# A change to a kernel

A Trainium2 kernel in raw Bass. Each change is traced through the code before it is run; then its result is given, and at the end why.

## The inputs

From the reference program:

~~~python
D_MODEL = 1024
BATCH = 1
SEQ = 256
DEPTH = 1
DEC_BATCH = 8
DEC_SEQ = 8
PAST_LEN = 2048
PAGE_SIZE = 128
MIX_WIDTH = D_MODEL
ATTN_WIDTH = MIX_WIDTH // 2
CONV_CH = MIX_WIDTH - ATTN_WIDTH
N_HEADS = 8
HEAD_DIM = ATTN_WIDTH // N_HEADS
MOBA_BLOCK = 256
MOBA_TOPK = 3
Q_CHUNK = 32
CONV_K = 31
GN_GROUPS = 8
D_FF = ((8 * D_MODEL // 3 + 255) // 256) * 256
DEEPNORM_ALPHA = (2.0 * DEPTH) ** 0.25
DEEPNORM_BETA = (8.0 * DEPTH) ** -0.25
LN_EPS = 1e-5
NEG_INF = -1e30
kernel_name = 'hymba_moba_conformer_macaron_decoder_step'
_drawn_inputs = setup_inputs
def setup_inputs(seed: int = 0) -> dict:
    key = jax.random.key(seed)
    ks = jax.random.split(key, 32)
    n_pages = PAST_LEN // PAGE_SIZE
    n_pool = (DEC_BATCH * n_pages * 5) // 4
    f32 = jnp.float32
    def nrm(k, shape, s):
        return jax.random.normal(k, shape, f32) * s
    w_in = nrm(ks[8], (DEPTH, D_MODEL, 3 * ATTN_WIDTH + 2 * CONV_CH), D_MODEL ** -0.5)
    w_in = w_in.at[:, :, 2 * ATTN_WIDTH:3 * ATTN_WIDTH].multiply(DEEPNORM_BETA)
    page_table = jax.random.permutation(ks[5], n_pool)[:DEC_BATCH * n_pages].reshape(DEC_BATCH, n_pages).astype(jnp.int32)
    return {
        'x_prompt': nrm(ks[0], (BATCH, SEQ, D_MODEL), 1.0),
        'x_sample': nrm(ks[1], (DEC_BATCH, DEC_SEQ, D_MODEL), 1.0),
        'cache_k': nrm(ks[2], (DEPTH, n_pool, N_HEADS, PAGE_SIZE, HEAD_DIM), 1.0),
        'cache_v': nrm(ks[3], (DEPTH, n_pool, N_HEADS, PAGE_SIZE, HEAD_DIM), 1.0),
        'state_conv': nrm(ks[4], (DEPTH, DEC_BATCH, CONV_K - 1, CONV_CH), 1.0),
        'page_table': page_table,
        'c_prompt': nrm(ks[6], (BATCH, D_MODEL), 1.0),
        'c_sample': nrm(ks[7], (DEC_BATCH, D_MODEL), 1.0),
        'w_ada': nrm(ks[9], (DEPTH, D_MODEL, 9 * D_MODEL), D_MODEL ** -0.5),
        'b_ada': nrm(ks[10], (DEPTH, 9 * D_MODEL), 0.02),
        'ffn1_wg': nrm(ks[11], (DEPTH, D_MODEL, D_FF), D_MODEL ** -0.5),
        'ffn1_wu': nrm(ks[12], (DEPTH, D_MODEL, D_FF), D_MODEL ** -0.5),
        'ffn1_wd': nrm(ks[13], (DEPTH, D_FF, D_MODEL), D_FF ** -0.5 * DEEPNORM_BETA),
        'w_in': w_in,
        'w_dw': nrm(ks[14], (DEPTH, CONV_K, CONV_CH), CONV_K ** -0.5),
        'b_dw': nrm(ks[15], (DEPTH, CONV_CH), 0.02),
        'gn_g': 1.0 + nrm(ks[16], (DEPTH, CONV_CH), 0.05),
        'gn_b': nrm(ks[17], (DEPTH, CONV_CH), 0.02),
        'beta_attn': 1.0 + nrm(ks[18], (DEPTH, ATTN_WIDTH), 0.05),
        'beta_conv': 1.0 + nrm(ks[19], (DEPTH, CONV_CH), 0.05),
        'w_out': nrm(ks[20], (DEPTH, MIX_WIDTH, D_MODEL), MIX_WIDTH ** -0.5 * DEEPNORM_BETA),
        'ffn2_wg': nrm(ks[21], (DEPTH, D_MODEL, D_FF), D_MODEL ** -0.5),
        'ffn2_wu': nrm(ks[22], (DEPTH, D_MODEL, D_FF), D_MODEL ** -0.5),
        'ffn2_wd': nrm(ks[23], (DEPTH, D_FF, D_MODEL), D_FF ** -0.5 * DEEPNORM_BETA),
        'ln_g': 1.0 + nrm(ks[24], (DEPTH, 3, D_MODEL), 0.05),
        'ln_b': nrm(ks[25], (DEPTH, 3, D_MODEL), 0.02),
    }
def setup_inputs(seed=0):
    import zlib
    import numpy as np
    out = dict(_drawn_inputs(seed))
    spreads = {}
    factors = {'b_dw': 8.0, 'gn_g': 7.606, 'gn_b': 22.089, 'beta_attn': 64.0, 'beta_conv': 8.0}
    for name, (base, spread) in spreads.items():
        noise = np.random.default_rng([zlib.crc32(name.encode()), seed]).standard_normal(out[name].shape)
        drawn = base * np.exp(spread * noise) if base else spread * noise
        out[name] = __import__('jax').numpy.asarray(drawn.astype(out[name].dtype))
    for name, factor in factors.items():
        out[name] = (out[name] * factor).astype(out[name].dtype)
    return out
~~~

## The kernel

This version passes the check below. Parts that the changes do not touch are left out, as marked.

~~~python
from contextlib import ExitStack
import numpy as np
import concourse.bass as bass
from concourse import mybir
F32 = mybir.dt.float32
F32R = mybir.dt.float32r
I32 = mybir.dt.int32
U32 = mybir.dt.uint32
ALU = mybir.AluOpType
ACT = mybir.ActivationFunctionType
AX = mybir.AxisListType.X
AXY = mybir.AxisListType.XY
P = 128
D = 1024
NCH = D // P
SEQ = 256
DB, DT = 8, 8
NS = DB * DT
T = SEQ + NS
NH, HD = 8, 64
AW = NH * HD
NHP = AW // P
CC = 512
NCC = CC // P
# ... lines 25 to 35 left out
UC = 256
RING = 4
UMAX = NCH * UC
CB = ST + SEQ + DB * (ST + DT)
SB = ST + DT
QG = 32
C_ID, C_SEL, C_LN, C_GN, C_REL = 0, P, P + 16, 2 * P + 16, 3 * P + 16
C_POS = C_REL + 3 * P
C_OWN = C_POS + 4 * P
C_IOTA = C_OWN + 120
C_RC = C_IOTA + 8
C_M = C_RC + 8
C_EPS = C_M + 1
# ... lines 49 to 55 stand in the diff
    c[:, C_ID:C_ID + P] = np.eye(P)
    c[:, C_LN:C_LN + P] = 1.0 / D
    c[:, C_GN:C_GN + P] = (p[:, None] // 64 == p[None, :] // 64) / 64.0
    for at, q0, keys in ((0, 0, P), (P, P, 2 * P)):
        rel = np.arange(keys)[None, :] - (q0 + p[:, None])
        c[:, C_REL + at:C_REL + at + keys] = np.where(rel <= 0, rel, -3e34)
    for r in range(9):
        c[r::QG, C_SEL + r] = 1.0
    col = np.arange(P)
    wide = np.arange(4 * P)
# ... lines 66 to 68 left out
    key = np.arange(120) - 56
    ok = (key[None, :] >= 0) & (key[None, :] <= t[:, None]) & (r[:, None] == h[:, None] % 2)
    c[:, C_OWN:C_OWN + 120] = np.where(ok, m[:, None] * (key[None, :] - t[:, None]), NEG)
    c[:, C_IOTA:C_IOTA + 8] = np.arange(8)[None, :]
    c[:, C_RC:C_RC + 8] = m[:, None] * (BLK * np.arange(8)[None, :] - PAST + (r - t)[:, None])
    c[:, C_M] = m
    c[:, C_EPS] = EPS
    c[:, C_SUM:C_SUM + P] = (h[:, None] == h[None, :]) & (t[:, None] == t[None, :])
    c[:, C_SWAP:C_SWAP + P] = (h[:, None] == h[None, :]) & (t[:, None] == t[None, :]) & (r[:, None] != r[None, :])
    for e in range(2):
# ... lines 79 to 84 stand in the diff
KVN, KV_RING = 64, 8
ADAN = 9 * D // UC
ADA_DN = ADAN - 6
FOLD = 32
ADA_ORDER = [0, 4, 1, 5, 2, 6, 3, 7]
# ... lines 90 to 94 left out
def down_size(u):
    return DN_CHUNKS[u % 3] * UC
# ... lines 97 to 106 left out
def head_turned(slot):
    return head_scored(slot - 2)
def head_done(slot):
    return head_scored(slot - 3)
MIX_ORDER = [4, 5, 6, 7, 0, 1, 2, 3]
# ... lines 112 to 118 stand in the diff
    return max((n for n in range(kvi) if kv_slot(n) == kv_slot(kvi)), default=None)
def keys_at(j, k):
    return (0, 8, 24, 40)[j] + k
def values_at(j, k):
    return (16, 32, 48, 56)[j] + k
def kv_chunk(kvi):
    for j in range(4):
        if 0 <= kvi - keys_at(j, 0) < 8:
            return "k", j, kvi - keys_at(j, 0)
        if 0 <= kvi - values_at(j, 0) < 8:
            return "v", j, kvi - values_at(j, 0)
SLOTS = 2
def slot_w(phase, u):
    if phase[0] == WIN[0]:
        return u % 3
    if phase[0] == WOUT[0]:
# ... lines 135 to 146 left out
def build(nc, i, o):
    es = ExitStack()
    with es:
        def sb(name, shape, dt=F32, stack=es):
            return stack.enter_context(nc.sbuf_tensor(name, shape, dt))
        def sem(name):
            return es.enter_context(nc.semaphore(name))
        bank = es.enter_context(nc.psum_tensor("bank", [P, 8, 512], F32))
        con = sb("con", [P, C_N])
        xT = sb("xT", [P, NCH, T])
        yT = sb("yT", [P, NCH, T])
        mh = sb("mh", [P, NCH, T], F32R)
        with ExitStack() as scope:
            s_even = sb("s_even", [P, NCH * T], F32, scope)
        ml = sb("ml", [P, NCH, T], F32R)
# ... lines 162 to 172 left out
        par2 = sb("par2", [P, 20])
        dwT = sb("dwT", [P, TAPS * NCC])
        fold_g = sb("fold_g", [P, 2, NCH, 9])
        fold_b = sb("fold_b", [P, 2, NCH, 9])
        cT = sb("cT", [P, NCH, QG])
        pages = sb("pages", [1, DB * NPG], I32)
        tmp = sb("tmp", [P, 4, T])
        rows = sb("rows", [P, 2, UC])
        with ExitStack() as scope:
            hh = sb("hh", [P, NF, T], F32R, scope)
            hl = sb("hl", [P, NF, T], F32R, scope)
# ... lines 184 to 188 left out
        with ExitStack() as scope:
            uT = sb("uT", [P, 12, T], F32, scope)
            cbuf = sb("cbuf", [P, NCC, CB], F32, scope)
            s_odd = sb("s_odd", [P, 2, PAST // 2 + NS], F32, scope)
            pT = sb("pT", [P, 2 * NBLK * P], F32, scope)
# ... lines 194 to 200 stand in the diff
            gate = sb("gate", [P, 2, 8], F32, scope)
            gmax = sb("gmax", [P, 2, 8], F32, scope)
            gidx = sb("gidx", [P, 2, 8], U32, scope)
            gidf = sb("gidf", [P, 2, 8], F32, scope)
            hit = sb("hit", [P, 2, 8, 3], F32, scope)
            ebase = sb("ebase", [P, 2, 8], F32, scope)
            bmax = sb("bmax", [P, 2, 2, 9], F32, scope)
            nmax = sb("nmax", [P, 2], F32, scope)
            ebias = sb("ebias", [P, 2], F32, scope)
            rt = sb("rt", [P, 2], F32, scope)
            ri = sb("ri", [P, 2, 2], F32, scope)
            ps_ = sb("ps_", [P, 3, 3 * P], F32, scope)
# ... lines 213 to 218 stand in the diff
        ksam = sflat[0:NS, 768:768 + AW]
        cout = sflat[0:ST, 1280:1280 + CC]
        ppT = pT[:, 0:768].rearrange("p (a c) -> p a c", a=2)
        ktok = pT[:, 1024:2048].rearrange("p (g c) -> p g c", g=2)
        csam = tmp[:, :, :].rearrange("p a t -> p (a t)")[0:NS, 2 * T:2 * T + CC]
        def squares(q):
            return tmp[:, 2 * q:2 * q + 2, :] if q < 2 else uT[:, 4 + 2 * q:6 + 2 * q, :]
        gsam = rows[:, 0, :].rearrange("p (c k) -> p c k", c=NCC)
# ... lines 227 to 230 left out
        def landed(phase, u):
            return araw[:, u, :] if phase is WOUT and u < 2 else raw[:, (phase[1] + u) % RING, :]
        def kv_raw(kvi):
            k = kv_slot(kvi)
            return raw[:, k, :] if k < RING else (araw, kvw)[k // 2 - 2][:, k % 2, :]
# ... lines 236 to 241 left out
        gnones = con[:, C_GN:C_GN + P]
        ld_c, c_t, ld_ident = sem("ld_c"), sem("c_t"), sem("ld_ident")
        ld_con, ld_par, ld_x, ld_pages, ld_state = sem("ld_con"), sem("ld_par"), sem("ld_x"), sem("ld_pages"), sem("ld_state")
        raw_in = [sem(f"raw_in{k}") for k in range(RING)]
        kv_in = [sem(f"kv_in{k}") for k in range(KV_RING)]
        w_hi, w_lo, w_used, ada_used = sem("w_hi"), sem("w_lo"), sem("w_used"), sem("ada_used")
        ada_in = [sem("ada_in0"), sem("ada_in1")]
        wo_in = [sem("wo_in0"), sem("wo_in1")]
        par_t, x_t, c_zero, c_silu, par_ready, x_in = (sem(n) for n in ("par_t", "x_t", "c_zero", "c_silu", "par_ready", "x_in"))
        ada_row, ada_t, ada_out = (sem(n) for n in ("ada_row", "ada_t", "ada_out"))
        m_ready, mh_ready, ml_ready, ax_ready, y_ready = (sem(n) for n in ("m_ready", "mh_ready", "ml_ready", "ax_ready", "y_ready"))
        mean_ready, yc_ready, sq_ready, sqsum_ready, var_ready, std_ready, xn_ready, x_ready = (
            sem(n) for n in ("mean_ready", "yc_ready", "sq_ready", "sqsum_ready", "var_ready", "std_ready", "xn_ready", "x_ready"))
        g_ready = [sem("g_ready1"), sem("g_ready2")]
        silu_ready = [sem("silu_ready1"), sem("silu_ready2")]
        u_ready = [sem("u_ready1"), sem("u_ready2")]
        h_ready = [sem("h_ready1"), sem("h_ready2")]
        hh_ready = [sem("hh_ready1"), sem("hh_ready2")]
        hl_ready = [sem("hl_ready1"), sem("hl_ready2")]
        n_ready = sem("n_ready")
        dve_step, act_step, pool_step = sem("dve_step"), sem("act_step"), sem("pool_step")
        win_mm, sig_ready, glu_ready, u_out = (sem(n) for n in ("win_mm", "sig_ready", "glu_ready", "u_out"))
        tok_t, tok_out, st_t, st_in, gl_t, gl_out = (sem(n) for n in ("tok_t", "tok_out", "st_t", "st_in", "gl_t", "gl_out"))
        pad_ready, conv_ready = sem("pad_ready"), sem("conv_ready")
        ps_mm, ps_ready, pmax_ready, pexp, pp_ready, pp_t, pp_out, pv_mm, pv_out = (
            sem(n) for n in ("ps_mm", "ps_ready", "pmax_ready", "pexp", "pp_ready", "pp_t", "pp_out", "pv_mm", "pv_out"))
        q_zero, q_ready = sem("q_zero"), sem("q_ready")
        gs_copy, gsum_ready, gate_mm, nmax_ready, swap_mm, rsum_mm, ri_ready = (
            sem(n) for n in ("gs_copy", "gsum_ready", "gate_mm", "nmax_ready", "swap_mm", "rsum_mm", "ri_ready"))
        kt_ready, kt_low, kt_high, k_used, s_evac, own_ready, eb_ready, ex_ready, pt_ready, pt_evac, v_used, av_evac = (
            sem(n) for n in ("kt_ready", "kt_low", "kt_high", "k_used", "s_evac", "own_ready", "eb_ready", "ex_ready",
                             "pt_ready", "pt_evac", "v_used", "av_evac"))
        acc_ready, acc_evac, at_mm = sem("acc_ready"), sem("acc_evac"), sem("at_mm")
# ... lines 275 to 280 stand in the diff
        stored_early, stored_conv = sem("stored_early"), sem("stored_conv")
        N_EARLY = 2 + DB + 1
        X_AT = 1
        def mod_chunks(u):
            return range(u - 2, u) if u and u % 2 == 0 else ()
# ... lines 286 to 301 left out
        def load_pages(eng, cache, kvi, page, xs=range(4)):
            slot = kv_raw(kvi)
            for x in xs:
                src = i["cache_" + cache][0][bass.ds(page[2 * x], 1)]
                if cache == "k":
                    eng.dma_start(slot[:, 512 * x:512 * x + 512], src.rearrange("a h (g r) d -> (a h g) (r d)", r=8)).then_inc(kv_in[kv_slot(kvi)], 16)
                else:
                    eng.dma_start(slot[x:P:4, :].rearrange("p (h f) -> p h f", h=NH),
                                  src.rearrange("a h (g r) d -> g (a h) (r d)", r=4)).then_inc(kv_in[kv_slot(kvi)], 16)
        @block.sync
        def _(sp):
            sp.dma_start(con[:, 0:C_LN], i["consts"][:, 0:C_LN]).then_inc(ld_ident, 16)
            def slot_of(phase, u):
                return (phase[1] + u) % RING
            def load(phase, u, src, size, wait):
                if wait is not None:
                    sp.wait_ge(*wait)
                k = slot_of(phase, u)
                sp.dma_start(raw[:, k, 0:size].rearrange("p (k c) -> p k c", c=UC), src).then_inc(raw_in[k], 16)
# ... lines 321 to 324 left out
            def cols(w, c):
                return w[0].rearrange("(k p) c -> p k c", p=P)[:, :, c]
            def load_ada(a, a_):
                if a_ >= ADA0 + 2:
                    sp.wait_ge(ada_used, a - 1)
                sp.dma_start(araw[:, a_ % 2, :].rearrange("p (k c) -> p k c", c=UC), cols(i["w_ada"], bass.ds(UC * a, UC))).then_inc(ada_in[a_ % 2], 16)
            for u in range(ADA0):
                if u >= RING:
                    sp.wait_ge(ada_used, u - RING + 1)
                sp.dma_start(raw[:, u % RING, :].rearrange("p (k c) -> p k c", c=UC),
                             cols(i["w_ada"], slice(UC * ADA_ORDER[u], UC * ADA_ORDER[u] + UC))).then_inc(raw_in[u % RING], 16)
# ... lines 336 to 356 left out
            sp.dma_start(con[:, C_LN:C_N], i["consts"][:, C_LN:C_N]).then_inc(ld_con, 16)
# ... lines 358 to 374 left out
            def store_conv():
                sp.wait_ge(gl_out, 2)
                for b in range(DB):
                    sp.dma_start(o["conv_sample_new"][0, b, ST - DT:ST, :], csam[DT * b:DT * b + DT, :]).then_inc(stored_conv, 16)
# ... lines 379 to 384 left out
            for kvi in range(KVN):
# ... lines 386 to 388 left out
                before = kv_before(kvi)
                if before is not None:
                    cache_b, jb, kb = kv_chunk(before)
                    sp.wait_ge(*((kt_ready, 2 * (8 * jb + kb + 1)) if cache_b == "k" else (v_used, 8 * jb + kb + 1)))
                elif kvi < RING:
                    sp.wait_ge(w_lo, WIN[0] + WIN[2] - RING + kvi + 1)
                else:
                    sp.wait_ge(w_used, WIN[0] + (9, 9, 10, 8)[kvi - RING])
                load_pages(sp, cache, kvi, numbers[8 * (k % 4 // 2) + k % 2:], range(3 if cache == "v" and j < 3 else 4))
                if kvi == KV_RING + 3:
                    store_keys()
                if kvi == 4 * KV_RING:
                    store_conv()
                if kvi == KVN - RING - 1:
                    for u in range(2):
# ... lines 404 to 410 stand in the diff
            for n in range(6):
                half, tt = n // 3, n % 3
                w = P if tt < 2 else NS
                c = slice(512 * half, 512 * half + 512)
                sp.wait_ge(out_row, n + 1)
                dst = o["y_prompt"][0, P * tt:P * tt + P, c] if tt < 2 else o["y_sample"].rearrange("b t f -> (b t) f")[:, c]
                sp.dma_start(dst, yrow[0:w, tt, c]).then_inc(stored, 16)
            sp.wait_ge(stored, 16 * (1 + 6 + 2 + DB))
            sp.wait_ge(stored_conv, 16 * DB)
            sp.wait_ge(stored_early, 16 * N_EARLY)
        @block.gpsimd
        def _(pool):
            def y_sums(n):
                for q in range(1, NCH - 1):
# ... lines 425 to 427 left out
                    pool.tensor_tensor(tmp[:, 3, :], yT[:, 0, :] if q == 1 else tmp[:, 3, :], yT[:, q, :], ALU.add).then_inc(ysum_step, 1)
            def scale_x(n):
                pool.wait_ge(*((h_ready[0], 2) if n == 0 else (x_ready, 8 * n)))
                pool.tensor_scalar(xT[:, :, :], xT[:, :, :], ALPHA, None, ALU.mult).then_inc(ax_ready, 1)
# ... lines 432 to 436 left out
            pool.dma_start(prow[0:TAPS * NCC, 2, :], i["w_dw"].rearrange("o k (r f) -> (o k r) f", f=P)).then_inc(ld_par, 16)
# ... lines 438 to 457 left out
            steps = 0
            for c in range(1, NCC):
# ... lines 460 to 462 left out
                for k in range(TAPS):
# ... lines 464 to 467 left out
                    pool.tensor_scalar(to[:, SEQ:T].rearrange("p (b t) -> p b t", b=DB), sam[:, :, k:k + DT], w, *more).then_inc(pool_step, 1)
                    steps += 1
                    if k:
                        pool.wait_ge(pool_step, steps)
# ... lines 472 to 479 left out
        def _(act):
            def hi(phase, u, size=NCH * UC, more=0):
                k = (phase[1] + u) % RING
                if phase is WOUT and u < 2:
                    act.wait_ge(wo_in[u], 16)
                else:
                    act.wait_ge(raw_in[k], raw_count(phase, u) + 16 // RING * more)
                n = slot_before(phase, u) + 1
                if n > 0:
                    act.wait_ge(w_used, n + more)
                if phase is WIN and u == 2:
                    act.wait_ge(ada_used, ADAN)
                if phase is WOUT and u < 2:
                    act.wait_ge(k_used, 32)
                if phase is WOUT and u == 2:
                    act.wait_ge(w_lo, WOUT[0] + 1)
                act.copy(wh(slot_w(phase, u))[:, 0:size], landed(phase, u)[:, 0:size]).then_inc(w_hi, 1)
# ... lines 497 to 503 left out
            def ada_rows(a, a_, b=4):
# ... lines 505 to 507 left out
                act.copy(rows[:, a_ % 2, :], bank[:, b + a_ % 2, 0:UC]).then_inc(ada_row, 1)
            def split_m(u):
                for n in mod_chunks(u):
                    act.wait_ge(m_ready, n + 1)
                    act.copy(mh[:, n, :], yT[:, n, :]).then_inc(mh_ready, 1)
# ... lines 513 to 525 left out
            def up(ffn, phase, down):
                gr, sr, hr, hhr = g_ready[ffn], silu_ready[ffn], h_ready[ffn], hh_ready[ffn]
                def body(pair, pair_):
# ... lines 529 to 534 left out
                    for cc in range(2):
# ... lines 536 to 541 left out
                        act.activation(tmp[:, cc, :], bank[:, cc, 0:T], ACT.Silu).then_inc(sr, 1)
# ... lines 543 to 546 left out
                    for cc in range(2):
                        act.wait_ge(hr, 2 * pair + cc + 1)
                        act.copy(hh[:, bass.ds(2 * pair + cc, 1), :].rearrange("p a t -> p (a t)"), tmp[:, 2 + cc, :]).then_inc(hhr, 1)
# ... lines 550 to 552 left out
            def down(phase, nxt):
                for u in range(phase[2]):
# ... lines 555 to 558 left out
                    elif nxt is not None:
                        hi(nxt, u + SLOTS - phase[2])
            def norm(n):
                for q in range(4):
                    act.wait_ge(yc_ready, 4 * n + q + 1)
                    act.activation(squares(q), yT[:, 2 * q:2 * q + 2, :], ACT.Square).then_inc(sq_ready, 1)
                act.wait_ge(var_ready, n + 1)
# ... lines 566 to 572 stand in the diff
                                   bias=par1[:, 96 + 8 * n + q:97 + 8 * n + q]).then_inc(x_ready, 1)
            up(0, UP1, DN1)
            down(DN1, WIN)
            hi(WIN, 2)
            norm(0)
            def tokens_out(e):
# ... lines 579 to 581 left out
                act.copy(tok[:, :, f:f + 256], bank[:, 4, :].rearrange("p (g c) -> p g c", g=2)).then_inc(tok_out, 1)
                act.wait_ge(tok_t, 2 * e + 2)
                act.copy(sam[:, f:f + 256], bank[0:NS, 5, 0:256]).then_inc(tok_out, 1)
            def queries_spread():
                act.wait_ge(u_out, 12)
                act.wait_ge(q_zero, 2)
                for e in range(2):
                    act.copy(qo[64 * e:64 * e + 64, :, :, 24 * e:24 * e + DT].rearrange("p b m t -> p m b t"),
                             uT[64 * e:64 * e + 64, 0:NHP, SEQ:T].rearrange("p m (b t) -> p m b t", b=DB))
                for r in range(2):
                    for e in range(2):
                        at = 16 * e + 8 * r
# ... lines 594 to 596 left out
            def glu_rows():
                act.wait_ge(gl_t, 1)
                act.copy(cout, bank[0:ST, 6, :]).then_inc(gl_out, 1)
                act.wait_ge(gl_t, 2)
                act.copy(csam, bank[0:NS, 7, :]).then_inc(gl_out, 1)
# ... lines 602 to 607 left out
            def prompt_turned(h):
# ... lines 609 to 611 left out
                act.copy(ppT[:, h % 2, :], bank[:, 7, 0:384]).then_inc(pp_out, 1)
            def prompt_out(m):
                act.wait_ge(pv_mm, 2 * m + 2)
                act.copy(yT[:, m, 0:SEQ], bank[:, 5, 256:512]).then_inc(pv_out, 1)
            for u, b in enumerate(WIN_ORDER):
                for cc in range(2):
# ... lines 618 to 620 left out
                    src = bank[:, 2 * (u % 2) + cc, 0:T]
                    if c >= 16:
                        act.activation(yT[:, c - 16, :], src, ACT.Sigmoid).then_inc(sig_ready, 1)
                    elif c < 4:
                        act.mul(uT[:, c, :], src, HD ** -0.5).then_inc(u_out, 1)
                    elif c < 12:
                        act.copy(uT[:, c, :], src).then_inc(u_out, 1)
# ... lines 628 to 633 left out
                    if slot == STATE_AT:
                        for g in range(2):
                            act.wait_ge(st_t, g + 1)
                            act.copy(cbuf[:, :, ST + SEQ + 4 * g * SB:ST + SEQ + 4 * (g + 1) * SB].rearrange("p c (b k) -> p c b k", b=4)[:, :, :, 0:ST],
                                     bank[:, 4 + g, 0:480].rearrange("p (c b k) -> p c b k", c=NCC, b=4)).then_inc(st_in, 1)
# ... lines 639 to 644 left out
            def last_heads(k):
# ... lines 646 to 651 left out
                if k == 2:
                    act.wait_ge(glu_ready, NCC)
                    act.copy(gsam.rearrange("p c (b t) -> p c b t", b=DB),
                             cbuf[:, :, ST + SEQ:CB].rearrange("p c (b k) -> p c b k", b=DB)[:, :, :, ST:SB]).then_inc(gs_copy, 1)
# ... lines 656 to 658 left out
            def keys_low(j, between={}):
                def last_page(k, page):
                    kvi = values_at(j - 1, k)
# ... lines 662 to 664 left out
                for k in range(8):
# ... lines 666 to 671 left out
                    act.copy(kT_view(k, 0), bank_keys(0)).then_inc(kt_low, 1)
# ... lines 673 to 678 left out
            def probs(j):
                act.wait_ge(eb_ready, j + 1)
                s = s_two[j % 2]
                for b2 in range(2):
                    ins = act.activation(s[:, b2, :], s[:, b2, :], ACT.Exp, bias=ebias[:, b2:b2 + 1], accum_out=rt[:, b2:b2 + 1])
                ins.then_inc(ex_ready, 1)
            def acc_out(j):
                act.wait_ge(acc_ready, j + 1)
                act.wait_ge(ri_ready, j + 1)
                for b2 in range(2):
                    ins = act.mul(acc[:, b2, :], bank[:, 7, 256 * b2:256 * b2 + 256], ri[:, j % 2, b2:b2 + 1])
                ins.then_inc(acc_evac, 1)
            def probs_turned(j):
                for r in range(4):
                    act.wait_ge(pt_ready, 5 * j + r + 1)
                    act.copy(pT[:, 512 * r:512 * r + 512], bank[:, 4 + r % 2, :]).then_inc(pt_evac, 1)
                act.wait_ge(pt_ready, 5 * j + 5)
                act.copy(po[:, :], bank[0:NS, 6, 0:2 * P]).then_inc(pt_evac, 1)
            def attn_out(j):
# ... lines 698 to 703 stand in the diff
            act.wait_ge(stored_early, 16 * N_EARLY)
            probs_turned(0)
            for j in range(1, 4):
# ... lines 707 to 733 stand in the diff
            hi(UP2, 1)
            norm(1)
            up(1, UP2, DN2)
            down(DN2, None)
            norm(2)
        @block.vector
        def _(dve):
            step = [0]
            def link(ins):
                ins.then_inc(dve_step, 1)
                step[0] = step[0] + 1
                dve.wait_ge(dve_step, step[0])
# ... lines 746 to 752 stand in the diff
                                  ALU.subtract).then_inc(w_lo, 1)
            def lo_down(phase, u):
                lo(phase, u, down_size(u))
            dve.memset(cT[:, :, :], 0.0).then_inc(c_zero, 1)
            dve.wait_ge(par_t, 1)
            dve.tensor_copy(par1[:, :], bank[:, 1, 0:120]).then_inc(par_ready, 1)
            dve.tensor_copy(par2[:, :], bank[:, 1, 128:148])
# ... lines 760 to 762 left out
            link(dve.tensor_scalar(one, one, 1.0, None, ALU.add))
            def ada_turn(a, a_, b=6):
                dve.wait_ge(ada_t, a + 1)
                at = 2 * (ADA_ORDER[a] if isinstance(a, int) and a < len(ADA_ORDER) else a)
                dve.tensor_tensor(adaT[:, bass.ds(at, 2), :], bank[:, b + a_ % 2, 0:18].rearrange("p (c r) -> p c r", c=2),
                                  par1[:, bass.ds(at, 2)].unsqueeze(2).to_broadcast([P, 2, 9]), ALU.add).then_inc(ada_out, 1)
# ... lines 769 to 777 left out
            def modulate(sub, n):
# ... lines 779 to 782 left out
                dve.tensor_tensor(samples(y), samples(y), per_seq(sh), ALU.add).then_inc(m_ready, 1)
            def low(n, count, src=yT):
                dve.wait_ge(mh_ready, count)
                dve.tensor_tensor(ml[:, n, :], src[:, n, :], mh[:, n, :].bitcast(F32), ALU.subtract).then_inc(ml_ready, 1)
            def add_residual(sub, n, src, ready):
# ... lines 788 to 791 left out
                dve.tensor_tensor(samples(yT[:, n, :]), samples(yT[:, n, :]), samples(xT[:, n, :]), ALU.add).then_inc(y_ready, 1)
            def up(ffn, phase, down):
                sr, ur, hr, hhr, hlr = silu_ready[ffn], u_ready[ffn], h_ready[ffn], hh_ready[ffn], hl_ready[ffn]
                def body(pair, pair_):
# ... lines 796 to 804 left out
                    for cc in range(2):
# ... lines 806 to 809 left out
                        dve.tensor_tensor(tmp[:, 2 + cc, :], bank[:, 2 + cc, 0:T], tmp[:, cc, :], ALU.mult).then_inc(hr, 1)
# ... lines 811 to 813 left out
                    for cc in range(2):
                        dve.wait_ge(hhr, 2 * pair + cc + 1)
                        f = bass.ds(2 * pair + cc, 1)
                        dve.tensor_tensor(hl[:, f, :].rearrange("p a t -> p (a t)"), tmp[:, 2 + cc, :],
                                          hh[:, f, :].rearrange("p a t -> p (a t)").bitcast(F32), ALU.subtract).then_inc(hlr, 1)
# ... lines 819 to 835 left out
            def norm(n, meanwhile=lambda: None):
                dve.wait_ge(mean_ready, n + 1)
                dve.wait_ge(y_ready, 8 * (n + 1))
                for q in range(4):
                    y = yT[:, 2 * q:2 * q + 2, :]
                    dve.tensor_tensor(y, y, bank[:, 0:1, 0:T].to_broadcast([P, 2, T]), ALU.subtract).then_inc(yc_ready, 1)
# ... lines 842 to 849 left out
                def scale(q):
                    y = yT[:, q, :]
                    dve.tensor_tensor(y, y, tmp[:, 1, :], ALU.mult).then_inc(xn_ready, 1)
                scale(0)
                for q in range(NCH):
                    if q + 1 < NCH:
                        scale(q + 1)
                    if n < 2:
# ... lines 858 to 862 left out
                        dve.tensor_tensor(samples(m), samples(m), per_seq(b), ALU.add).then_inc(m_ready, 1)
# ... lines 864 to 901 left out
            def prompt_scores(h):
# ... lines 903 to 906 left out
                dve.scalar_tensor_tensor(sc, con[:, C_REL:C_REL + 384], 2.0 ** -(h + 1), bank[:, 6, 0:384], ALU.mult, ALU.add).then_inc(ps_ready, 1)
# ... lines 908 to 910 left out
            def prompt_probs(h):
# ... lines 912 to 914 left out
                dve.tensor_scalar(ps_[:, h % 3, P:3 * P], ps_[:, h % 3, P:3 * P], pr[:, h % 3, 1:2], None, ALU.mult).then_inc(pp_ready, 1)
            lo(WIN, 2)
            for u, b in enumerate(WIN_ORDER):
                for cc in range(2):
# ... lines 919 to 921 left out
                    if win_kind(u) == 1:
# ... lines 923 to 925 left out
                        src = bank[:, 2 * (u % 2) + cc, :]
                        dve.tensor_tensor(cbuf[:, c, ST:ST + SEQ], src[:, 0:SEQ], yT[:, c, 0:SEQ], ALU.mult)
                        dve.tensor_tensor(cbuf[:, c, ST + SEQ:CB].rearrange("p (b k) -> p b k", b=DB)[:, :, ST:SB],
                                          samples(src), samples(yT[:, c, :]), ALU.mult).then_inc(glu_ready, 1)
# ... lines 930 to 938 left out
            def score_chunk(j, g):
# ... lines 940 to 947 left out
                dve.scalar_tensor_tensor(sc, con[:, C_POS:C_POS + 512], con[:, C_M:C_M + 1], sbk, ALU.mult, ALU.add).then_inc(s_evac, 1)
# ... lines 949 to 998 left out
            def sums_ready(j):
                dve.wait_ge(rsum_mm, j + 1)
                dve.reciprocal(ri[:, j % 2, :], bank[:, 6, 320:322]).then_inc(ri_ready, 1)
# ... lines 1002 to 1010 left out
            for j in range(1, 4):
                if j > 1:
                    keys_high(j)
                score_chunk(j, 3)
                own_added(j)
                blocks_chosen(j)
# ... lines 1017 to 1049 stand in the diff
                    lo(WOUT, u + 2)
                elif u == 3:
                    lo(UP2, 0)
                for cc in range(2):
                    n = 2 * u + cc
                    add_residual(1, n, bank[:, 2 * (u % 2) + cc, :], (n_ready, 4 + u + 1) if cc == 0 else (w_used, WOUT[0] + u + 1))
            norm(1, lambda: lo(UP2, 1))
# ... lines 1057 to 1065 left out
        def _(pe):
# ... lines 1067 to 1069 left out
            def turn_params():
# ... lines 1071 to 1073 left out
                pe.transpose(bank[:, 1, 256:380], prow[0:TAPS * NCC, 2, :], ident[0:124, 0:124]).then_inc(par_t, 1)
# ... lines 1075 to 1122 left out
            def products(targets, parts, ready, start=True, stop=True):
                for n, (kk, h_, l_) in enumerate(parts):
                    ready(n)
                    for b, slot, cc, done in targets:
                        c = slice(UC * kk + P * cc, UC * kk + P * cc + P)
                        last = stop and n == len(parts) - 1
                        pe.matmul(bank[:, b, 0:T], wh(slot)[:, c], h_, start=start and n == 0, stop=False)
                        pe.matmul(bank[:, b, 0:T], wh(slot)[:, c], l_, start=False, stop=False)
                        ins = pe.matmul(bank[:, b, 0:T], wl(slot)[:, c], h_, start=False, stop=last)
                        if last:
                            ins.then_inc(done, 1)
            def m_parts(order):
                return [(kk, mh[:, kk, :], ml[:, kk, :]) for kk in order]
            def up(ffn, phase, ml0):
                gr, sr, ur, hr = g_ready[ffn], silu_ready[ffn], u_ready[ffn], h_ready[ffn]
                def body(pair, pair_):
                    if pair_ == 0 and ffn == 1:
                        pe.wait_ge(w_lo, phase[0] + 2)
                        products([(0, slot_w(phase, 0), 0, gr), (1, slot_w(phase, 0), 1, w_used), (2, slot_w(phase, 1), 0, ur)],
                                 m_parts(range(NCH)), lambda n: pe.wait_ge(ml_ready, ml0 + n + 1))
                        product(3, slot_w(phase, 1), 1, m_parts(range(NCH))).then_inc(w_used, 1)
                        return
                    for x in range(2):
                        u, u_ = 2 * pair + x, 2 * pair_ + x
                        pe.wait_ge(w_lo, phase[0] + u + 1)
                        if pair_ == 0 and x == 0:
                            products([(cc, slot_w(phase, u_), cc, (gr, w_used)[cc]) for cc in range(2)],
                                     m_parts(range(NCH)), lambda n: pe.wait_ge(ml_ready, ml0 + n + 1))
# ... lines 1151 to 1215 left out
            def turn_tokens(e):
                at = (8, 4)[e % 2] + 2 * (e // 2)
# ... lines 1218 to 1288 left out
            def turn_keys(j, k, half):
# ... lines 1290 to 1292 left out
                for x in range(4):
                    for q in range(2):
                        at = 512 * x + HD * (4 * q + 2 * half)
# ... lines 1296 to 1298 left out
            def scores(j, k):
# ... lines 1300 to 1304 left out
                if j == 0 and k == 2:
                    pe.wait_ge(pv_out, 4)
                if k % 2 == 0:
# ... lines 1308 to 1311 left out
                    elif j:
                        pe.wait_ge(pt_evac, 5 * j)
# ... lines 1314 to 1339 left out
            def parities(ready, count, matrix, at, src, n, done):
                pe.wait_ge(ready, count)
                pe.matmul(bank[:, 6, at:at + n], con[:, matrix:matrix + P], src, start=True, stop=True).then_inc(done, 1)
            def gate_sum(j):
                parities(gsum_ready, j + 1, C_SUM, 256, gsum[:, j % 2].rearrange("p b n -> p (b n)"), 16, gate_mm)
            def max_swap(j):
                parities(nmax_ready, j + 1, C_SWAP, 288, nmax[:, :], 2, swap_mm)
            def prob_sum(j):
                parities(ex_ready, j + 1, C_SUM, 320, rt[:, :], 2, rsum_mm)
            def pair_probs(j):
# ... lines 1350 to 1353 left out
                for r in range(4):
                    if r >= 2:
                        pe.wait_ge(pt_evac, 5 * j + r - 1)
                    for x in range(4):
                        at = 512 * (r % 2) + 256 * (x % 2) + 128 * (x // 2)
# ... lines 1359 to 1364 left out
            def pair_values(j, between):
                if j:
                    pe.wait_ge(av_evac, j)
                for k in range(8):
                    c, b2 = k % 4, k // 4
                    kvi = values_at(j, k)
                    raw_wait(kvi)
                    values = kv_raw(kvi).rearrange("p (h f) -> p h f", h=NH)
                    for i_ in range(2):
                        at = P * (8 * b2 + 2 * c + i_)
                        for g4 in range(NHP):
                            ins = pe.matmul(bank[QG * g4:QG * g4 + QG, 7, 256 * b2:256 * b2 + 256].rearrange("p (e f) -> p e f", e=2),
                                            pT[:, at + QG * g4:at + QG * g4 + QG], values[:, 2 * g4:2 * g4 + 2, P * i_:P * i_ + P],
                                            start=(c == 0 and i_ == 0), stop=False)
                    ins.then_inc(v_used, 1)
                    if k in between:
                        between[k]()
                    if c == 3:
                        for g4 in range(NHP):
                            diagonal = bank[QG * g4:QG * g4 + QG, 7, 256 * b2:256 * b2 + 256].rearrange("p (a d) -> p a d", a=4)[:, 0:4:3, :]
                            ins = pe.matmul(diagonal, po[:, P * b2 + QG * g4:P * b2 + QG * g4 + QG],
                                            vsam[:, P * g4:P * g4 + P].rearrange("k (e d) -> k e d", e=2), start=False, stop=True)
                ins.then_inc(acc_ready, 1)
            def attn_turn(j):
                pe.wait_ge(acc_evac, j + 1)
                for b2 in range(2):
                    for e in range(2):
                        for r in range(2):
                            at = C_TURN + QG * (2 * e + r)
                            ins = pe.matmul(bank[64 * e:64 * e + 64, 7, QG * b2:QG * b2 + QG], acc[:, b2, HD * (2 * e + r):HD * (2 * e + r) + HD],
                                            con[:, at:at + QG], start=r == 0, stop=r == 1)
# ... lines 1396 to 1400 left out
            pair_keys(1, {1: lambda: gate_sum(0), 3: lambda: max_swap(0), 6: lambda: prob_sum(0)})
            pair_probs(0)
            pe.wait_ge(pt_evac, 5)
            own_scores(1)
            def next_pair(j):
# ... lines 1406 to 1417 stand in the diff
                pe.wait_ge(conv_ready, NCC - 1)
                for c in range(NCC):
                    pe.matmul(bank[:, c, 0:T], gnones, yT[:, NCC + c, :], start=True, stop=True).then_inc(gm_mm, 1)
# ... lines 1421 to 1434 stand in the diff
                for cc in range(2):
                    pe.wait_ge(y_ready, 8 + 2 * (u - 2) + cc + 1)
                    ins = product(2 * (u % 2) + cc, slot_w(WOUT, u), cc, m_parts(MIX_ORDER))
                    ins.then_inc(n_ready if cc == 0 else w_used, 1)
# ... lines 1439 to 1460 left out
    arrays, ins, outs = {}, {}, {}
# ... lines 1462 to 1464 left out
        ins[name] = nc.dram_tensor(f"in_{name}", a.shape, mybir.dt.from_np(a.dtype), kind="ExternalInput").ap()
# ... lines 1466 to 1470 left out
~~~

## The check

Each version is built for the chip and then run in the instruction-level simulator with its race detector on. The run must end, and the outputs must be finite and agree with the reference within bounds. A version can fail by a data race, a semaphore race, a deadlock, NaN or inf, wrong values, a read of memory that it has not written, or a refusal by the build. The simulator fills memory that was never written with NaN and refuses most reads of bytes that still belong to an earlier tile. The race detector takes semaphore waits and drains, with what follows from them, as order. Queue order serves between TensorE's matmuls and transposes, except in the row-tile case below; on another engine it does not order a compute instruction's write after an earlier compute instruction's read, whatever the distance. It also counts as data races, when nothing orders them, two engines on one PSUM bank and 32-partition quadrant, reads included; two matmuls from different row tiles of one tiling mode into one bank and quadrant; and two Pool instructions in which different Q7 cores both read or both write the same 16 partitions, the cores being counted from each operand's start partition. A wait on an engine's compute instruction covers its earlier compute instructions. Most reads of SBUF or PSUM bytes last written under another tensor's name are refused, padding included.

## Change 1, to the kernel above

~~~diff
--- before.py
+++ after.py
@@ -49,7 +49,9 @@
 C_SUM = C_EPS + 1
 C_SWAP = C_SUM + P
 C_TURN = C_SWAP + P
-C_N = C_TURN + P
+C_GSUM = C_TURN + P
+C_GOUT = C_GSUM + QG
+C_N = C_GOUT + P
 def constants():
     c = np.zeros((P, C_N), np.float32)
     p = np.arange(P)
@@ -79,6 +81,8 @@
         for r_ in range(2):
             at = C_TURN + QG * (2 * e + r_)
             c[:, at:at + QG] = ((h[:, None] == 2 * (col[None, :QG] // 8) + e) & (r[:, None] == r_) & (t[:, None] == col[None, :QG] % 8))
+    c[:, C_GSUM:C_GSUM + 2] = (p[:, None] // 64 == np.arange(2)[None, :]) / 64.0
+    c[:, C_GOUT:C_GOUT + P] = p[:, None] % QG == col[None, :] // 64
     return c
 UP1, DN1, WIN, WOUT, UP2, DN2 = (0, 8, 22), (22, 30, 12), (34, 42, 10), (44, 50, 4), (48, 54, 22), (70, 76, 12)
 ADA0 = 8
@@ -112,7 +116,7 @@
 def raw_count(phase, u):
     return 16 * ((phase[1] + u) // RING + 1)
 def kv_slot(kvi):
-    return kvi % (KV_RING if kvi < KVN - 8 else RING)
+    return kvi % KV_RING if kvi < KVN - 8 else (0, 1, 2, 3, 6, 7, 2, 3)[kvi - KVN + 8]
 def kv_turn(kvi):
     return sum(kv_slot(n) == kv_slot(kvi) for n in range(kvi))
 def kv_before(kvi):
@@ -194,7 +198,6 @@
             po = sb("po", [NS, 2 * P], F32, scope)
             qb = sb("qb", [P, DB, NH, QG], F32, scope)
             qo = sb("qo", [P, DB, NHP, QG], F32, scope)
-            acc = sb("acc", [P, 2, 2 * P], F32, scope)
             vtok = sb("vtok", [P, 2, AW], F32, scope)
             vsam = sb("vsam", [NS, AW], F32, scope)
             gsum = sb("gsum", [P, 2, 2, 8], F32, scope)
@@ -213,6 +216,7 @@
             pm = sb("pm", [P, 3, 2], F32, scope)
             pz = sb("pz", [P, 3, 2], F32, scope)
             pr = sb("pr", [P, 3, 2], F32, scope)
+        acc = ps_[:, 0:2, 0:2 * P]
         s_two = (s_even[:, 0:PAST + 2 * NS].rearrange("p (b c) -> p b c", b=2), s_odd[:, :, :])
         sflat = s_odd[:, :, :].rearrange("p b c -> p (b c)")
         strow = pT[0:4 * ST, 0:2 * CC].rearrange("p (g c) -> p g c", g=2)
@@ -275,6 +279,7 @@
         conv_prompt, conv_sample = sem("conv_prompt"), sem("conv_sample")
         gm_mm, gc_ready, gq_ready, gv_mm, gs_ready, gx_ready, gy_ready = (
             sem(n) for n in ("gm_mm", "gc_ready", "gq_ready", "gv_mm", "gs_ready", "gx_ready", "gy_ready"))
+        gr_ready, ge_mm = sem("gr_ready"), sem("ge_mm")
         ysum_step = sem("ysum_step")
         fold_step, fold_ready = sem("fold_step"), sem("fold_ready")
         out_t, out_row, stored = sem("out_t"), sem("out_row"), sem("stored")
@@ -404,7 +409,7 @@
                         sp.wait_ge(v_used, 16 + 5 + u)
                         sp.dma_start(araw[:, u, :].rearrange("p (k c) -> p k c", c=UC), cols(i["w_out"], slice(UC * u, UC * u + UC))).then_inc(wo_in[u], 16)
             for u in range(2, WOUT[2]):
-                load(WOUT, u, cols(i["w_out"], slice(UC * u, UC * u + UC)), NCH * UC, (v_used, 24 + 3 + u))
+                load(WOUT, u, cols(i["w_out"], slice(UC * u, UC * u + UC)), NCH * UC, (v_used, 24 + u - 1))
             load_up(UP2, 1)
             store_values()
             load_down(DN2, 1)
@@ -566,7 +571,7 @@
                 act.activation(tmp[:, 0, :], bank[:, 1, 0:T], ACT.Sqrt, bias=con[:, C_EPS:C_EPS + 1]).then_inc(std_ready, 1)
                 for q in range(NCH):
                     if n < 2:
-                        act.wait_ge(m_ready, 8 * (1 + 2 * n) + q + 1)
+                        act.wait_ge(m_ready, 8 * (1 + n) + q + 1)
                         act.copy(mh[:, q, :], uT[:, q, :]).then_inc(mh_ready, 1)
                     act.wait_ge(xn_ready, 8 * n + q + 1)
                     act.activation(xT[:, q, :], yT[:, q, :], ACT.Identity, scale=par1[:, 72 + 8 * n + q:73 + 8 * n + q],
@@ -698,6 +703,11 @@
                 act.wait_ge(at_mm, j + 1)
                 act.copy(yT[:, 0:NHP, SEQ + 2 * DT * j:SEQ + 2 * DT * (j + 1)].rearrange("p m (b t) -> p m b t", b=2),
                          bank[:, 7, 0:NS].rearrange("p (b m t) -> p m b t", b=2, m=NHP)).then_inc(av_evac, 1)
+            def group_squares():
+                act.wait_ge(stored_conv, 16 * DB)
+                for c in range(NCC):
+                    act.wait_ge(gc_ready, c + 1)
+                    act.activation(tmp[:, c, :], yT[:, NCC + c, :], ACT.Square).then_inc(gq_ready, 1)
             act.wait_ge(ld_pages, 16)
             keys_low(0, {k: lambda k=k: last_heads(k) for k in range(4)})
             keys_low(1, {5: lambda: probs(0)})
@@ -707,27 +717,26 @@
                 if j > 1:
                     keys_low(j)
                 probs(j)
+                if j == 3:
+                    group_squares()
                 acc_out(j - 1)
                 probs_turned(j)
                 attn_out(j - 1)
-            act.wait_ge(stored_conv, 16 * DB)
-            for c in range(NCC):
-                act.wait_ge(gc_ready, c + 1)
-                act.activation(tmp[:, c, :], yT[:, NCC + c, :], ACT.Square).then_inc(gq_ready, 1)
-            for c in range(NCC):
-                act.wait_ge(gv_mm, c + 1)
-                act.activation(tmp[:, c, :], bank[:, c, 0:T], ACT.Sqrt, bias=con[:, C_EPS:C_EPS + 1]).then_inc(gs_ready, 1)
+            act.wait_ge(gv_mm, 1)
+            act.activation(tmp[:, 0, :], bank[:, 0, 0:T], ACT.Sqrt, bias=con[:, C_EPS:C_EPS + 1]).then_inc(gs_ready, 1)
+            hi(WOUT, 0)
             for c in range(NCC):
                 act.wait_ge(gx_ready, c + 1)
                 act.activation(tmp[:, c, :], yT[:, NCC + c, :], ACT.Silu, scale=par2[:, 4 + c:5 + c], bias=par2[:, 8 + c:9 + c]).then_inc(gy_ready, 1)
-            for n, c in enumerate(MIX_ORDER):
-                act.wait_ge(m_ready, 16 + n + 1)
-                act.copy(mh[:, c, :], yT[:, c, :]).then_inc(mh_ready, 1)
-                if n == NCC - 1:
-                    hi(WOUT, 0)
-                    hi(WOUT, 1)
-                    acc_out(3)
-                    attn_out(3)
+                act.wait_ge(gy_ready, c + 1)
+                act.mul(mh[:, NCC + c, :], tmp[:, c, :], par2[:, 16 + c:17 + c]).then_inc(mh_ready, 1)
+            hi(WOUT, 1)
+            acc_out(3)
+            attn_out(3)
+            act.wait_ge(av_evac, 4)
+            act.wait_ge(pv_out, 4)
+            for c in range(NHP):
+                act.mul(mh[:, c, :], yT[:, c, :], par2[:, 12 + c:13 + c]).then_inc(mh_ready, 1)
             hi(WOUT, 2)
             hi(WOUT, 3)
             hi(UP2, 0)
@@ -746,7 +755,7 @@
             def lo(phase, u, size=NCH * UC, more=0):
                 dve.wait_ge(w_hi, phase[0] + u + 1 + more)
                 if phase is WOUT and u < 2:
-                    dve.wait_ge(v_used, 24)
+                    dve.wait_ge(v_used, 24 + 5 + u)
                 if phase is WOUT and u == 2:
                     dve.wait_ge(w_lo, WOUT[0] + 2)
                 dve.tensor_tensor(wl(slot_w(phase, u))[:, 0:size], landed(phase, u)[:, 0:size], wh(slot_w(phase, u))[:, 0:size].bitcast(F32),
@@ -1017,33 +1026,30 @@
                 for b2 in range(2):
                     blocks_added(j, b2)
                 bias_ready(j)
+                if j == 3:
+                    for c in range(NCC):
+                        dve.wait_ge(gm_mm, c + 1)
+                        y = yT[:, NCC + c, :]
+                        dve.tensor_tensor(y, y, bank[:, c, 0:T], ALU.subtract).then_inc(gc_ready, 1)
                 sums_ready(j)
                 if j < 3:
                     conv_taps(taps[j], taps[j + 1])
+            dve.wait_ge(gs_ready, 1)
+            dve.reciprocal(tmp[:, 1, :], tmp[:, 0, :]).then_inc(gr_ready, 1)
             for c in range(NCC):
-                dve.wait_ge(gm_mm, c + 1)
+                dve.wait_ge(ge_mm, c + 1)
                 y = yT[:, NCC + c, :]
-                dve.tensor_tensor(y, y, bank[:, c, 0:T], ALU.subtract).then_inc(gc_ready, 1)
+                dve.tensor_tensor(y, y, bank[:, c, 0:T], ALU.mult).then_inc(gx_ready, 1)
+            def low_mix(n, src, at):
+                c = MIX_ORDER[n]
+                dve.wait_ge(mh_ready, 16 + n + 1)
+                dve.scalar_tensor_tensor(ml[:, c, :], src, par2[:, at:at + 1], mh[:, c, :].bitcast(F32), ALU.mult, ALU.subtract).then_inc(ml_ready, 1)
+            lo(WOUT, 0)
             for c in range(NCC):
-                dve.wait_ge(gs_ready, c + 1)
-                y = yT[:, NCC + c, :]
-                link(dve.reciprocal(tmp[:, c, :], tmp[:, c, :]))
-                dve.tensor_tensor(y, y, tmp[:, c, :], ALU.mult).then_inc(gx_ready, 1)
-            for c in range(NCC):
-                dve.wait_ge(gy_ready, c + 1)
-                dve.tensor_scalar(yT[:, NCC + c, :], tmp[:, c, :], par2[:, 16 + c:17 + c], None, ALU.mult).then_inc(m_ready, 1)
-                if c:
-                    low(NCC + c - 1, 16 + c)
-            low(7, 16 + NCC)
-            lo(WOUT, 0)
+                low_mix(c, tmp[:, c, :], 16 + c)
             lo(WOUT, 1)
-            dve.wait_ge(av_evac, 4)
-            dve.wait_ge(pv_out, 4)
             for c in range(NHP):
-                dve.tensor_scalar(yT[:, c, :], yT[:, c, :], par2[:, 12 + c:13 + c], None, ALU.mult).then_inc(m_ready, 1)
-                if c:
-                    low(c - 1, 16 + NCC + c)
-            low(NHP - 1, 24)
+                low_mix(NCC + c, yT[:, c, :], 12 + c)
             dve.wait_ge(ax_ready, 2)
             for u in range(WOUT[2]):
                 if u < 2:
@@ -1406,12 +1412,14 @@
                 if j > 1:
                     pair_keys(j)
                     pe.wait_ge(pt_evac, 5 * j)
-                pair_values(j - 1, {0: lambda: gate_sum(j), 2: lambda: max_swap(j), 5: lambda: prob_sum(j)})
+                steps = {0: lambda: gate_sum(j), 2: lambda: max_swap(j), 5: lambda: prob_sum(j)}
+                if j == 3:
+                    steps[3] = group_means
+                pair_values(j - 1, steps)
+                if j == 3:
+                    group_variances()
                 pair_probs(j)
                 attn_turn(j - 1)
-            for j in range(1, 4):
-                next_pair(j)
-            pe.wait_ge(pt_evac, 20)
             def group_means():
                 pe.wait_ge(conv_prompt, TAPS)
                 pe.wait_ge(conv_sample, TAPS)
@@ -1421,14 +1429,25 @@
             def group_variances():
                 for c in range(NCC):
                     pe.wait_ge(gq_ready, c + 1)
-                    pe.matmul(bank[:, c, 0:T], gnones, tmp[:, c, :], start=True, stop=True).then_inc(gv_mm, 1)
+                    ins = pe.matmul(bank[QG * c:QG * c + QG, 0, 0:T], con[:, C_GSUM:C_GSUM + QG], tmp[:, c, :], start=True, stop=True)
+                ins.then_inc(gv_mm, 1)
+            def group_scales():
+                pe.wait_ge(gr_ready, 1)
+                for c in range(NCC):
+                    pe.matmul(bank[:, c, 0:T], con[QG * c:QG * c + QG, C_GOUT:C_GOUT + P], tmp[QG * c:QG * c + QG, 1, :],
+                              start=True, stop=True).then_inc(ge_mm, 1)
+            for j in range(1, 4):
+                next_pair(j)
+            pe.wait_ge(pt_evac, 20)
             first = [(2 * u + cc, slot_w(WOUT, u), cc, (n_ready, w_used)[cc]) for u in range(2) for cc in range(2)]
-            def conv_half(u):
+            def conv_half(u, c0, c1):
                 pe.wait_ge(w_lo, WOUT[0] + u + 1)
-                products(first[2 * u:2 * u + 2], m_parts(MIX_ORDER[:NCC]), lambda n: pe.wait_ge(ml_ready, 16 + n + 1), stop=False)
-            pair_values(3, {0: group_means, 2: group_variances, 6: lambda: conv_half(0)})
-            conv_half(1)
+                products(first[2 * u:2 * u + 2], m_parts(MIX_ORDER[c0:c1]), lambda n: pe.wait_ge(ml_ready, 16 + c0 + n + 1),
+                         start=c0 == 0, stop=False)
+            pair_values(3, {2: group_scales, 6: lambda: conv_half(0, 0, NCC)})
+            conv_half(1, 0, 2)
             attn_turn(3)
+            conv_half(1, 2, NCC)
             products(first, m_parts(MIX_ORDER[NCC:]), lambda n: pe.wait_ge(ml_ready, 16 + NCC + n + 1), start=False)
             for u in range(2, WOUT[2]):
                 pe.wait_ge(w_lo, WOUT[0] + u + 1)
~~~

### Trace

1. Hunks in order:
- Constants: `C_GSUM` (32 columns) and `C_GOUT` (128 columns) added; `con` grows 640 B.
- `kv_slot`: chunks 56..63 go to slots 0,1,2,3,6,7,2,3.
- `acc` becomes a view of `ps_[:, 0:2, 0:256]`, freeing 2 KiB in the scope.
- New semaphores `gr_ready`, `ge_mm`.
- SP: WOUT loads 2 and 3 wait for `v_used` 25 and 26.
- ACT `norm`: `m_ready` base 8*(1+n).
- ACT: `group_squares` moves into j=3; one Sqrt into `tmp[:, 0, :]`; Silu and the mh products are rearranged.
- DVE: `lo` waits 29/30; the means move into j=3; one reciprocal into `tmp[:, 1, :]`; `low_mix` replaces the scaled yT and `low`.
- PE: means and variances move to j=3; variances packed into bank 0; `group_scales` spreads into banks 0..3; `conv_half` takes a range.

2. Constants. `C_GSUM` column 0 is 1/64 for p<64, column 1 for p>=64, the other 30 are zero. A matmul with K=128, M=32 writes the group variances of chunk c to partitions 32c and 32c+1 and zeros to the remaining 30. All 128 partitions of bank 0 are written over 320 columns, so the Sqrt reads written data and zeros give sqrt(EPS), whose reciprocal is finite. `C_GOUT` row 32c+r selects columns 64r..64r+63, returning each group's factor to its 64 channels. The arithmetic is right, and `C_LN:C_N` loads the new columns.

3. Do the ring slots clash? `kv_before(60)` is 54, a value chunk of j=2, k=6: SP waits `v_used` 23, which the read of chunk 54 gives. `kv_before(62)` is 58: `v_used` 8*3+2+1 = 27. WOUT u=2 goes to raw slot (50+2)%4 = 0, whose last chunk is 56, read at `v_used` 25; u=3 goes to slot 1, chunk 57, count 26. The new waits 25 and 26 match. Slots 4 and 5 (`araw`) are still freed at 21 and 22 for WOUT u<2. `lo` waits 29 and 30, the counts that free slots 6 and 7 after chunks 60 and 61. The body of `slot_w` for WOUT is left out.

4. `acc` over `ps_`. The first write is `acc_out(0)`, after `acc_ready` 1, an increment of a TensorE instruction. The prompt transposes that read `ps_` stand earlier on TensorE as far as printed (`scores(0, 2)` already waits `pv_out` 4), and the wait covers them. DVE's writes of the probabilities precede those transposes through `pp_ready`. Reads by `attn_turn` use the name `ps_`, written under that name.

5. Counts. The mix no longer increments `m_ready`. Its producers are modulate (1..8), norm 0 (9..16), norm 1 (17..24). ACT in norm 1 waits 8*2+q+1 = 17..24. `mh_ready` keeps its eight mix increments, 17..24, and `low_mix` waits 16+n+1. `ml_ready` keeps eight too.

6. Is there a cycle at j=3? PE in `pair_values(2)` runs gate_sum(3) at k=0, max_swap(3) at 2, means at 3, prob_sum(3) at 5. DVE after `bias_ready(3)` waits `gm_mm`; that needs the convolution taps, DVE's own of which are finished at j=2. ACT runs probs(3), then squares on `gc_ready`, then acc_out(2). PE's variances wait `gq_ready`, which ACT gives before it needs anything later from PE. `stored_conv` comes from stores issued at chunk 32. This runs through.

7. The final stretch. PE at k=2 of pair 3 waits `gr_ready`; DVE gives it after `gs_ready`, ACT after `gv_mm`. DVE's `lo(WOUT, 0)` waits `v_used` 29, which PE reaches at k=4 without needing DVE again; `conv_half(0,0,4)` stands at k=6. `conv_half(1,0,2)` needs `lo(WOUT,1)`, not `attn_turn(3)`. No cycle is visible.

8. PSUM. The variances write bank 0 after `gq_ready` 1, which follows `gc_ready` 1, DVE's read of that bank. The four outputs lie in different quadrants with the same full row range. `group_scales` rewrites bank 0 after `gr_ready`, after the Sqrt's read. Its four row tiles write four different banks. `conv_half` enters banks 0 and 1 after `ml_ready` 17, a DVE increment that follows all four multiplies reading banks 0..3. These accesses are ordered.

9. `tmp` after the packing. Sqrt into slot 0 follows `gv_mm`, after all variance matmuls have read the squares. The reciprocal into slot 1 follows `gs_ready`, also after them. Who still reads slot 1? Every matmul of `group_scales`: `tmp[QG * c:QG * c + QG, 1, :]` for c=0..3, all in `tmp[:, 1, :]`. Who next writes it? ACT's `act.activation(tmp[:, c, :], ...Silu...)` at c=1, over all 128 partitions of slot 1.

10. The chain to that Silu: ACT waits `gx_ready` 2; DVE's second multiply waits `ge_mm` 2; `ge_mm` 2 is the completion of the matmuls for c=0 and c=1. The matmuls for c=2 and c=3 read partitions 64..95 and 96..127 of slot 1 and raise `ge_mm` to 3 and 4. Does any other wait of ACT cover them? Between the Sqrt and Silu 1 ACT waits in `hi(WOUT, 0)` on `wo_in[0]`, `k_used` 32 and an earlier `w_used`, then on `gx_ready` 1 and its own `gy_ready` 1. None is raised at or after those two matmuls. DVE does wait for `ge_mm` 3 and 4, but only after its increment of `gx_ready` to 2.

11. Does issue order help? PE's order covers only PE against PE, and the Trainium skill's overview says the engines run in parallel and meet only through semaphores. So the write of slot 1 is unordered with two reads of it. At c=0 the Silu hits slot 0, whose reader, the reciprocal, is covered by `gx_ready` 1. Slots 2 and 3 hold squares already consumed by `gv_mm`. The old code had a separate slot per chunk, so one chunk's count sufficed; the shared slot 1 breaks that.

12. `low_mix` reads `tmp[:, c, :]` after `mh_ready`, an ACT increment behind the Silu; later ACT instructions do not rewrite those slots before norm. yT rows 0..3 are read by ACT after `av_evac` 4 and `pv_out` 4. Both are ordered.

13. Ranking: the only fault found is the write of `tmp[:, 1, :]` by Silu 1 against the `group_scales` matmuls for c=2 and c=3. It is missing from the order on every schedule, whether or not the timing would spoil values. The forecast is a data race in SBUF.

Verdict before the run: it fails with a data race (chance of passing: 5 in 100).

### Result

The version failed with a data race.

~~~text
RaceCondition: Single-core race (core 0)
WRITE(tmp) without proper synchronization with prior op READ(tmp) which is PE instruction #3733, but this WRITE is only synchronized with PE instructions through #3732.
Prior Instruction I-9411 :  PE Matmult out=[dt.float32@bank_set+1024:[[4096, 128], [1, 320]]] in=[dt.float32@tmp_set+82240:[[1280, 32], [1, 320]], dt.float32@con_set+128442:[[1978, 32], [1, 128]]] start_tensor_calc=True stop_tensor_calc=True tile_size=(32, 128) tile_position=(64, 0)  update:S[ge_mm]++1
Current Instruction I-3658 : ACT Activation wait:S[gx_ready]>=2 out=[dt.float32@tmp_set+320:[[1280, 128], [1, 320]]] in=[dt.float32@yT_set+1600:[[2560, 128], [1, 320]], dt.float32@par2_set+9:[[20, 128], [1, 1]], dt.float32@par2_set+5:[[20, 128], [1, 1]], 0] func=ActivationFunctionType.Silu  update:S[gy_ready]++1
~~~

## Trying a fix

Steps 9 and 10 found this fault. PE #3733, at `tile_position=(64, 0)`, is the `group_scales` read for c=2; I-3658 is the Silu for c=1, whose `gx_ready` 2 covers PE only through #3732. ACT needs `ge_mm` 4 before overwriting slot 1, which also covers the c=3 read.

~~~diff
--- before.py
+++ after.py
@@ -726,4 +726,5 @@
             act.activation(tmp[:, 0, :], bank[:, 0, 0:T], ACT.Sqrt, bias=con[:, C_EPS:C_EPS + 1]).then_inc(gs_ready, 1)
             hi(WOUT, 0)
+            act.wait_ge(ge_mm, NCC)
             for c in range(NCC):
                 act.wait_ge(gx_ready, c + 1)
~~~

The fourth `ge_mm` increment comes from the last matmul that reads `tmp[:, 1, :]`, so every Silu now follows all four reads. The wait stands after the Sqrt, and the four matmuls need only `gr_ready`, which needs nothing later from ACT, so no cycle appears. Other uses of the shared slots wait on counts that follow the last reader. The remaining risk is a second fault in left-out weight-slot code, hidden because the run stopped here. Chance of passing: 87 in 100.

The patched version passed the check.

The run confirms that `ge_mm` 4 orders every `group_scales` read before the Silus and closes no cycle; the patched version was not run on a chip. The patch cures the fault and keeps the whole change. It gives up some overlap: the Silu at c=0, on slot 0, and the `act.mul` behind it no longer may start while the matmuls for c=1 to 3 are open. Placing the wait just before the Silu at c=1 would keep that.

## Why change 1 failed

The deciding rule comes from the Trainium skill's architecture overview: engines run in parallel and synchronise only through semaphores, so unsynchronised access to the same memory is a real hazard. Before the change only DVE read a slot between its Sqrt and its Silu, and `gx_ready` c+1 followed that read. On a chip nothing in this code would stop a late c=2 or c=3 matmul from reading Silu outputs as scales.

The trace in hindsight. The forecast was right. Step 10 decided it, by following `gx_ready` 2 back to `ge_mm` 2; step 9 had set out the shared slot. The message confirms the c=2 reader; the c=3 read that the trace also named has the same gap, though the detector stopped at the first.

Recounted and holding: 23 and 27 for the ring, 25 and 26 for the WOUT loads, 29 and 30 in `lo`, 17..24 for `m_ready`.

Step 3 left the body of `slot_w` open, and step 4 rested on unprinted prompt transposes for the reuse of `ps_`. The patched version's pass shows that the simulator's check found nothing against those, nor against the absence of a cycle in steps 6 and 7.

To carry over. When per-chunk buffers are merged into one shared slot, check that whatever next overwrites the slot is ordered after the reads of every chunk. A per-chunk count that reaches it through another engine covers only the chunks that the other engine's waits had covered by then.
